# A change to a kernel

A Trainium2 kernel in Tile. Each change is traced through the code before it is run; then its result is given, and at the end why.

## The inputs

From the reference program:

~~~python
D_MODEL = 1024
BATCH = 1
SEQ = 512
DEPTH = 2
N_MIXERS = 2
EPS = 1e-6
SSM_EXPAND = 2
SSM_D_INNER = SSM_EXPAND * D_MODEL
SSM_HEAD_DIM = 64
SSM_HEADS = SSM_D_INNER // SSM_HEAD_DIM
SSM_GROUPS = 8
SSM_HEADS_PER_GROUP = SSM_HEADS // SSM_GROUPS
SSM_STATE = 128
SSM_CONV = 4
SSM_CHUNK = 128
SSM_BC_DIM = SSM_GROUPS * SSM_STATE
SSM_CONV_DIM = SSM_D_INNER + 2 * SSM_BC_DIM
SSM_IN_DIM = SSM_D_INNER + SSM_CONV_DIM + SSM_HEADS
ATT_HEAD_DIM = 64
ATT_Q_HEADS = D_MODEL // ATT_HEAD_DIM
ATT_KV_HEADS = 4
ATT_GQA = ATT_Q_HEADS // ATT_KV_HEADS
ATT_WIDTH = ATT_Q_HEADS * ATT_HEAD_DIM
ATT_KV_WIDTH = ATT_KV_HEADS * ATT_HEAD_DIM
ATT_IN_DIM = 2 * ATT_WIDTH + 2 * ATT_KV_WIDTH
WINDOW = 128
ATT_BLOCK = 128
ROPE_THETA = 500000.0
ROPE_DIM = ATT_HEAD_DIM // 4
N_SSM_LAYERS = (DEPTH + 1) // 2
N_ATT_LAYERS = DEPTH // 2
CHUNK = 64
D_CONV = D_MODEL // 2
N_CONV_GROUPS = 4
CONV_WIDTH = 31
D_POOL = D_MODEL // 2
POOL_WINDOWS = (2, 4, 8, 16)
HG_HEADS = 8
HG_DV = HG_DK
def setup_inputs(seed=0):
    out = dict(first_inputs(seed))
    for name, value in second_inputs(seed + 1).items():
        if name != "x":
            out[name + "_2"] = value
    return out
def setup_inputs(seed=0):
    import zlib
    import numpy as np
    out = dict(_drawn_inputs(seed))
    spreads = {}
    factors = {'att_sinks': 6.453,
     'cp_dw_b_2': 8.0,
     'cp_ln_g_2': 3.464,
     'cp_ln_b_2': 8.0,
     'cp_pool_scale_2': 2.769,
     'hg_gn_g_2': 3.843}
    for name, (base, spread) in spreads.items():
        noise = np.random.default_rng([zlib.crc32(name.encode()), seed]).standard_normal(out[name].shape)
        drawn = base * np.exp(spread * noise) if base else spread * noise
        out[name] = __import__('jax').numpy.asarray(drawn.astype(out[name].dtype))
    for name, factor in factors.items():
        out[name] = (out[name] * factor).astype(out[name].dtype)
    return out
~~~

## The kernel

This version passes the check below. Parts that the changes do not touch are left out, as marked.

~~~python
from contextlib import ExitStack
import numpy as np
import concourse.bass as bass
import concourse.tile as tile
from concourse import mybir
from concourse.bass_utils import run_bass_kernel_spmd
F32 = mybir.dt.float32
F32R = mybir.dt.float32r
AF = mybir.ActivationFunctionType
ALU = mybir.AluOpType
AX = mybir.AxisListType
PSUM = bass.MemoryType.PSUM
P = 128
T = 512
NK = 8
NEG = -1.0e30
class Ctx:
    def layer(self, es, name, products):
        lp = es.enter_context(self.tc.tile_pool(name=name, bufs=1))
        self.ps = es.enter_context(self.tc.tile_pool(name="p" + name, bufs=products, space=PSUM))
        self.bufs = {"mm": products, "tr": 2, "ln": 1}
        return lp, self.ps
class Weights:
    def __init__(self, cx):
        self.cx = cx
        self.chunks = []
        self.pool = set()
        self.raw = {}
# ... lines 29 to 31 left out
        self.at = 0
    def add(self, ap, n, pool=False):
        if pool:
            self.pool.add(len(self.chunks))
        self.chunks.append((ap, n))
    def _dma(self):
        ap, n = self.chunks[self.nd]
        t = self.cx.wp.tile([P, 2048], F32, tag="raw", name="raw", bufs=2)
        self.cx.nc.sync.dma_start(out=t[:, :n], in_=ap)
        self.raw[self.nd] = t
        self.nd += 1
    def _split(self):
# ... lines 44 to 47 left out
        for j in range(0, n, 1024):
            m = min(1024, n - j)
            h = self.cx.wp.tile([P, 1024], F32R, tag="wh", name="wh", bufs=4)
            l = self.cx.wp.tile([P, 1024], F32R, tag="wl", name="wl", bufs=4)
# ... lines 52 to 56 left out
            out.append((h, l))
# ... lines 58 to 65 left out
    def next(self, ahead=2):
        self.prefetch(ahead)
        got = self.parts.pop(self.at)
        self.at += 1
        return got
def mm3(cx, out, wh, wl, xh, xl, start, stop):
    mm = cx.nc.tensor.matmul
    mm(out=out, lhsT=wh, rhs=xh, start=start, stop=False)
    mm(out=out, lhsT=wh, rhs=xl, start=False, stop=False)
    mm(out=out, lhsT=wl, rhs=xh, start=False, stop=stop)
def mmk(cx, out, w, nk, xs, k0=0, first=True, last=True, m=P, a=0, half=None):
    h, l = w
    t = slice(None) if half is None else slice(256 * half, 256 * half + 256)
    for j in range(nk):
        s = slice((a + j) * m, (a + j + 1) * m)
        xh, xl = xs[k0 + j]
        mm3(cx, out, h[:, s], l[:, s], xh[:, t], xl[:, t], first and j == 0, last and j == nk - 1)
def outer(cx, outs, ws, xs, half=None):
    for k in range(NK):
        for o, w in zip(outs, ws):
            o_ = o if half is None else o[:, 256 * half : 256 * half + 256]
            mmk(cx, o_, w, 1, xs, k, k == 0, k == NK - 1, a=k, half=half)
def split_scaled(cx, hi, lo, x, g):
    nc = cx.nc
    nc.scalar.activation(out=hi, in_=x, func=AF.Copy, scale=g)
    nc.vector.scalar_tensor_tensor(
        out=lo, in0=x, scalar=g, in1=hi.bitcast(F32), op0=ALU.mult, op1=ALU.subtract
    )
def split(cx, hi, lo, x):
    nc = cx.nc
    nc.scalar.copy(hi, x)
    nc.vector.tensor_tensor(out=lo, in0=x, in1=hi.bitcast(F32), op=ALU.subtract)
def xpair(cx, k):
    hi = cx.cp.tile([P, T], F32R, tag=f"xh{k}", name=f"xh{k}")
    lo = cx.cp.tile([P, T], F32R, tag=f"xl{k}", name=f"xl{k}")
    return hi, lo
class Norm:
    def __init__(self, cx, n, dim, add):
        self.cx, self.n, self.dim, self.eng = cx, n, dim, add
        self.i = 0
        self.acc = cx.tp.tile([P, T], F32, tag="acc", name="acc", bufs=1)
# ... lines 107 to 109 left out
    def add(self, x, t=slice(0, T), final=None):
        cx, nc = self.cx, self.cx.nc
        final = self.i == self.n - 1 if final is None else final
        if self.i == 0:
            nc.scalar.square(self.acc[:, t], x)
        else:
            sq = cx.tp.tile([P, T], F32, tag="sq", name="sq", bufs=2)
            nc.scalar.square(sq[:, t], x)
            if final:
                self.last = sq
            else:
                self.eng.tensor_tensor(out=self.acc[:, t], in0=self.acc[:, t], in1=sq[:, t], op=ALU.add)
        self.i += 1
    def sums(self, half=None, tag="mm"):
        cx, nc = self.cx, self.cx.nc
        c0, n = (0, 4) if half is None else (2 * half, 2)
        ps = cx.ps.tile([P, T], F32, tag=tag, name="ss", bufs=cx.bufs[tag])
        terms = [t for t in (self.acc, self.last) if t is not None]
# ... lines 128 to 133 left out
        cs = slice(c0, c0 + n)
# ... lines 135 to 142 left out
        nc.gpsimd.tensor_tensor(out=r, in0=v, in1=cx.mhalf[:, :n], op=ALU.pow)
        self.dg = cx.tp.tile([P, 4, P], F32, tag="sq", name="dg", bufs=2)
# ... lines 145 to 150 left out
    def spread(self, half=None, tag="mm"):
        cx = self.cx
        n = 4 if half is None else 2
        ps2 = cx.ps.tile([P, T], F32, tag=tag, name="rsb", bufs=cx.bufs[tag])
        cx.nc.tensor.matmul(out=ps2[:, : n * P], lhsT=cx.ones, rhs=self.dg[:, :n], start=True, stop=True)
        return ps2
    def finish(self, tag="mm"):
        self.sums(tag=tag)
        return self.spread(tag=tag)
class Normed:
    def __init__(self, cx, gain):
        self.cx, self.gain = cx, gain
        self.xs = [xpair(cx, k) for k in range(NK)]
        self.rs = cx.cp.tile([P, T], F32, tag="rs", name="rs")
        self.norm = Norm(cx, NK, 1024, cx.nc.vector)
    def split(self, k, t=slice(0, T)):
        hi, lo = self.xs[k]
        split_scaled(self.cx, hi[:, t], lo[:, t], self.cx.X[k][:, t], self.gain(k))
    def split_all(self):
        for k in range(NK):
# ... lines 171 to 177 stand in the diff
        self.cx.nc.scalar.copy(self.rs, self.norm.spread(tag=tag))
def mamba(cx):
    nc, sp = cx.nc, cx.sp
    with ExitStack() as es:
        lp, ps = cx.layer(es, "l0", 3)
        nm = Normed(cx, lambda k: cx.v("pre_norm", k))
        xs, rs = nm.xs, nm.rs
        nm.split_all()
        H2 = 64
        (w,) = cx.w.next()
        ww = list(cx.w.next())
        pd = ps.tile([P, T], F32, tag="mm", name="pd")
        px = ps.tile([P, T], F32, tag="mm", name="pu")
        for k in range(NK):
# ... lines 192 to 199 stand in the diff
            where = {"sa": "z0", "sb": "z0", "sc": "z1", "sd": "z1", "dt": "hs", "acs": "hs"}[tag]
            return lp.tile([H2, T], F32, tag=where, name=tag, bufs=2)
        x_ = small("sa")
        nc.vector.tensor_tensor(out=x_, in0=pd[:H2], in1=rs[:H2], op=ALU.mult)
        nc.vector.tensor_scalar(
            out=x_, in0=x_, scalar1=cx.v("dt_bias", 0, H2), scalar2=None, op0=ALU.add
# ... lines 206 to 234 left out
        for c in range(4):
            s = slice(c * P, (c + 1) * P)
# ... lines 237 to 247 left out
        nc.gpsimd.dma_start(out=R[64:72], in_=cx.I["selc"])
# ... lines 249 to 260 left out
        for c in range(3):
            s = slice(c * P, (c + 1) * P)
# ... lines 263 to 278 left out
        def token_rows():
            pt = ps.tile([P, T], F32, tag="tr", name="pt", bufs=2)
# ... lines 281 to 290 left out
        G = [dict() for _ in range(8)]
        def conv(g, which, w, vt):
            if w is None:
                pu = (px, px1)[vt]
            else:
                pu = ps.tile([P, T], F32, tag="mm", name="pu")
                mmk(cx, pu, w, NK, xs)
            u = lp.tile([P, T], F32, tag="u", name="u", bufs=2)
            nc.vector.tensor_tensor(out=u, in0=pu, in1=rs, op=ALU.mult)
            o = lp.tile([P, T], F32, tag=which, name=which, bufs=2)
            nc.scalar.activation(
                out=o, in_=u, func=AF.Identity, scale=cx.v("conv_w", 4 * vt + 3), bias=cx.v("conv_b", vt)
            )
            for j in (2, 1, 0):
                d = 3 - j
                nc.vector.scalar_tensor_tensor(
                    out=o[:, d:], in0=u[:, : T - d], scalar=cx.v("conv_w", 4 * vt + j), in1=o[:, d:],
                    op0=ALU.mult, op1=ALU.add,
                )
            nc.scalar.activation(out=o, in_=o, func=AF.Silu)
            G[g][which] = o
        def gate(g, i, w):
            pu = ps.tile([P, T], F32, tag="mm", name="pu")
            mmk(cx, pu, w, NK, xs)
            o = lp.tile([P, T], F32, tag=f"z{i}", name=f"z{i}", bufs=2)
            nc.vector.tensor_tensor(out=o, in0=pu, in1=rs, op=ALU.mult)
            nc.scalar.activation(out=o, in_=o, func=AF.Silu)
            G[g][f"z{i}"] = o
        def inputs(g, i, w):
            if i < 2:
                conv(g, f"x{i}", w, 2 * g + i)
            elif i == 2:
                conv(g, "B", w, 16 + g)
            elif i == 3:
                conv(g, "C", w, 24 + g)
            else:
                gate(g, i - 4, w)
        def tokens(g, i):
            d = G[g]
            p_ = ps.tile([P, T], F32, tag="tr", name="tr", bufs=2)
            for c in range(4):
                s = slice(c * P, (c + 1) * P)
# ... lines 333 to 337 left out
            h = slice(2 * i, 2 * i + 2)
# ... lines 339 to 350 left out
        def scores(g):
            d = G[g]
            p_ = ps.tile([P, T], F32, tag="cb", name="cb", bufs=1)
            for c in range(4):
                s = slice(c * P, (c + 1) * P)
                nc.tensor.matmul(out=p_[:, s], lhsT=d["B"][:, s], rhs=d["C"][:, s], start=True, stop=True)
            d["cb"] = p_
            d["lt"] = lp.tile([72, 6, P], F32R, tag="lt", name="lt", bufs=2)
            nc.gpsimd.dma_start(out=d["lt"][0:64], in_=cx.I["selh"][:, g])
            nc.gpsimd.dma_start(out=d["lt"][64:72, 0:4], in_=scr[:, 4 * g : 4 * g + 4])
        def btok(g):
            d = G[g]
            p_ = ps.tile([P, T], F32, tag="tr", name="tr", bufs=2)
            for c in range(3):
                s = slice(c * P, (c + 1) * P)
# ... lines 366 to 368 left out
        def states(g):
# ... lines 370 to 372 left out
            for c in range(3):
                p_ = ps.tile([P, T], F32, tag="tr", name="st", bufs=2)
# ... lines 375 to 388 left out
        def decays(g, h):
            d = G[g]
            p_ = ps.tile([P, T], F32, tag="seg", name="seg", bufs=1)
            nc.tensor.matmul(out=p_, lhsT=d["lt"][:, h], rhs=R, start=True, stop=False)
# ... lines 393 to 397 left out
            nc.vector.tensor_tensor(out=m, in0=m, in1=d["cb"], op=ALU.mult)
            d[h] = m
        def diagonal(g, h):
# ... lines 401 to 404 left out
            for c in range(4):
                s = slice(c * P, (c + 1) * P)
# ... lines 407 to 409 left out
        def finish(g, i):
            d = G[g]
            t = 2 * g + i
            pe = ps.tile([P, T], F32, tag="tr", name="eb", bufs=2)
# ... lines 414 to 419 left out
            po = ps.tile([P, T], F32, tag="tr", name="yo", bufs=2)
            for c in range(3):
                s = slice(c * P, (c + 1) * P)
                nc.tensor.matmul(
                    out=po[:, s], lhsT=d["hs"][:, c, 64 * h0 : 64 * h0 + 128],
                    rhs=d["C"][:, (c + 1) * P : (c + 2) * P], start=True, stop=True,
                )
            nc.vector.tensor_tensor(out=eb, in0=eb, in1=po[:, :384], op=ALU.mult)
# ... lines 428 to 436 left out
        def gained(n):
            for t in range(len(ys), n):
                tag = ("xh" if t < 8 else "xl") + str(t % 8)
                hi = cx.cp.tile([P, T], F32R, tag=tag, name=f"yh{t}")
                lo = lp.tile([P, T], F32R, tag="y", name=f"yl{t}", bufs=17)
                split_scaled(cx, hi, lo, Y[t], cx.v("gate_norm", t))
                ys.append((hi, lo))
        out = []
        def early(i):
            if i % 2 == 0:
                w = cx.w.next()
                p_ = ps.tile([P, T], F32, tag="mm", name="po")
                out.append((p_, w))
                mmk(cx, p_, w[0], 8, ys, 0, True, False)
            else:
                p_, w = out[-1]
                mmk(cx, p_, w[1], 6, ys, 8, False, False)
        for g in range(9):
            for i in range(6):
                if g == 0 and i < 2:
                    inputs(0, i, None)
                elif g < 8:
                    if not ww:
                        ww = list(cx.w.next())
                    inputs(g, i, ww.pop(0))
# ... lines 462 to 491 left out
        for p_, w in out:
            mmk(cx, p_, w[1], 2, ys, 14, False, True, a=6)
        rsy = lp.tile([P, T], F32, tag="z0", name="rsy", bufs=2)
        nc.scalar.copy(rsy, ny.finish(tag="tr"))
        def product(m, p_):
            if m < 2:
                return out[m][0]
            p_ = ps.tile([P, T], F32, tag="mm", name="po")
            for i, w in enumerate(cx.w.next()):
                mmk(cx, p_, w, 8, ys, 8 * i, i == 0, i == 1)
            return p_
        return post_norm(cx, lp, 0, product, rsy, ["x0", "x0", "x1", "x1", "B", "B", "C", "C"], {})
def post_norm(cx, lp, layer, product, rsy, tags, bufs):
    nc = cx.nc
    norm = Norm(cx, NK, 1024, nc.vector)
    out = []
    for m in range(NK):
        p_ = product(m, None)
        o = lp.tile([P, T], F32, tag=tags[m], name=f"o{m}", bufs=bufs.get(tags[m], 2))
        if rsy is not None:
# ... lines 512 to 514 left out
        norm.add(o)
        out.append(o)
    cx.w.prefetch(1)
    norm.sums()
    cx.w.prefetch(2)
    rp = cx.tp.tile([P, T], F32, tag="sq", name="rp", bufs=2)
    nc.scalar.copy(rp, norm.spread())
    name, col = (("pre_norm", 8), ("norm_mix", 0))[layer]
    nm = Normed(cx, lambda k: cx.v(name, col + k))
    for m in range(NK):
# ... lines 525 to 527 left out
        nc.vector.tensor_tensor(out=cx.X[m], in0=cx.X[m], in1=out[m], op=ALU.add)
        nm.split(m)
    return nm
def rope_tables(cx, lp):
    nc = cx.nc
    TWO_PI_INV = 0.15915494309189535
    MAGIC = 12582912.0
# ... lines 535 to 543 stand in the diff
    nc.vector.tensor_scalar(out=k, in0=ang, scalar1=TWO_PI_INV, scalar2=MAGIC, op0=ALU.mult, op1=ALU.add)
    nc.vector.tensor_scalar(out=k, in0=k, scalar1=MAGIC, scalar2=None, op0=ALU.subtract)
    for c in (C1, C2, C3):
        nc.vector.scalar_tensor_tensor(out=ang, in0=k, scalar=-c, in1=ang, op0=ALU.mult, op1=ALU.add)
    nc.vector.tensor_scalar(
        out=ang, in0=ang, scalar1=3.1415925, scalar2=-3.1415925, op0=ALU.min, op1=ALU.max
    )
    nc.scalar.activation(out=sinT, in_=ang, func=AF.Sin)
    nc.vector.tensor_scalar(out=sinT, in0=sinT, scalar1=cx.v("sgn", 0), scalar2=None, op0=ALU.mult)
    nc.scalar.activation(out=cosT, in_=ang, func=AF.Sin, scale=0.5)
# ... lines 554 to 556 left out
def attention(cx, nm):
    nc, sp = cx.nc, cx.sp
    with ExitStack() as es:
        lp, ps = cx.layer(es, "l1", 3)
        cx.amask = lp.tile([P, 2, 256], F32, tag="amask", name="amask")
        nc.gpsimd.dma_start(out=cx.amask, in_=cx.I["amask"])
        cosT, sinT = rope_tables(cx, lp)
        xs, rs = nm.xs, nm.rs
# ... lines 565 to 572 stand in the diff
        def value(half):
            pv = ps.tile([P, T], F32, tag="sc", name="pv", bufs=2)
            for b in range(2):
                c = 2 * half + b
                for k in range(NK):
                    h, l = ww[k // 4]
                    s = slice(256 * (k % 4), 256 * (k % 4) + 256)
                    xh, xl = (x[:, c * P : (c + 1) * P] for x in xs[k])
# ... lines 581 to 588 left out
        nm.spread("tr")
# ... lines 590 to 593 left out
        def rope(pq):
            q = lp.tile([P, T], F32, tag="qr", name="qr", bufs=2)
# ... lines 596 to 602 left out
        for j in range(2):
            kr = rope(first[j])
            for r in (0, 64):
                own, other = slice(r, r + 64), slice(64 - r, 128 - r)
# ... lines 607 to 618 left out
                KH.append(kh)
                KL.append(kl)
        D = [dict() for _ in range(8)]
        OS = [None] * 8
        def product(w):
            p_ = ps.tile([P, T], F32, tag="mm", name="pq")
            mmk(cx, p_, w, NK, xs)
            return p_
        def query(t, pq):
# ... lines 628 to 630 left out
            for r in (0, 64):
                own, other = slice(r, r + 64), slice(64 - r, 128 - r)
# ... lines 633 to 637 left out
                d["q"].append(qs)
# ... lines 639 to 645 left out
        def score(t, n):
# ... lines 647 to 652 left out
            for i in range(2):
                kv = 2 * (t // 4) + i
                ks = slice(n * P, n * P + 256)
# ... lines 656 to 663 left out
            d["p"].append(pt)
        def softmax(t):
            d = D[t]
            nm = sp.tile([P, 8], F32, tag="nm", name="nm")
            nc.vector.tensor_scalar(out=nm, in0=d["m"], scalar1=-1.0, scalar2=None, op0=ALU.mult)
            se = sp.tile([P, 8], F32, tag="se", name="se")
            for n in range(4):
                for i in range(2):
                    c = 2 * n + i
                    nc.scalar.activation(
                        out=d["p"][n][:, i], in_=d["p"][n][:, i], func=AF.Exp, bias=nm[:, c : c + 1],
# ... lines 675 to 678 left out
            nc.vector.tensor_tensor(
                out=es_.rearrange("p (n i) -> p n i", i=2), in0=nm.rearrange("p (n i) -> p n i", i=2),
# ... lines 681 to 686 left out
        def values(t):
            d = D[t]
            po = ps.tile([P, T], F32, tag="po", name="po", bufs=1)
            for n in range(4):
# ... lines 691 to 697 left out
                tr = ps.tile([P, 2, 2, P], F32, tag="tr", name="tr", bufs=2)
                pT = lp.tile([P, 2, 2, P], F32, tag="pT", name="pT", bufs=2)
                for i in range(2):
                    for b in range(b0, 2):
                        nc.tensor.transpose(tr[:, b, i], pt[:, i, b * P : (b + 1) * P], cx.ident)
                nc.scalar.copy(pT[:, b0:], tr[:, b0:])
                for b in range(b0, 2):
                    for i in range(2):
                        kv = 2 * (t // 4) + i
                        nc.tensor.matmul(
                            out=po[64 * i : 64 * i + 64, n * P : (n + 1) * P],
# ... lines 709 to 712 left out
            nc.vector.tensor_tensor(out=o, in0=po, in1=d["g"], op=ALU.mult)
            hi = lp.tile([P, T], F32R, tag=f"oh{t}", name=f"oh{t}")
            lo = lp.tile([P, T], F32R, tag=f"ol{t}", name=f"ol{t}")
            split(cx, hi, lo, o)
            OS[t] = (hi, lo)
        query(0, first[2])
        gate(0, first[3])
        for t in range(1, 9):
# ... lines 721 to 723 left out
            if t < 8:
                w = cx.w.next()
# ... lines 726 to 731 left out
        ww = []
        def output(m, _):
            if m % 2 == 0:
                ww[:] = cx.w.next()
            p_ = ps.tile([P, T], F32, tag="mm", name="po")
            mmk(cx, p_, ww[m % 2], NK, OS)
            return p_
        return post_norm(cx, lp, 1, output, None, ["p", "p", "p", "p", "p", "p", "qs0", "qs0"], {"p": 6})
def residual(cx, m, p_):
    cx.nc.vector.tensor_tensor(out=cx.X[m], in0=p_, in1=cx.X[m], op=ALU.add)
def ffn(cx, layer):
    nc = cx.nc
    with ExitStack() as es:
        lp, ps = cx.layer(es, f"ffn{layer}", 8)
        nm = Normed(cx, lambda k: cx.v("norm_ffn", 8 * layer + k))
        nm.split_all()
        xs, rs = nm.xs, nm.rs
        us = []
        def gated(m, pb, pa):
# ... lines 751 to 756 left out
            hi = lp.tile([P, T], F32R, tag=f"uh{m}", name=f"uh{m}")
            lo = lp.tile([P, T], F32R, tag=f"ul{m}", name=f"ul{m}")
            split(cx, hi, lo, b)
            us.append((hi, lo))
        for m in range(22):
            wb, wa = cx.w.next()
# ... lines 763 to 770 stand in the diff
            mmk(cx, pa, wa, NK, xs)
            if m == 1:
                nm.spread()
                gated(0, *held)
            gated(m, pb, pa)
        for m in range(NK):
            p_ = ps.tile([P, T], F32, tag="mm", name="po")
            for i in range(2):
                w0, w1 = cx.w.next()
                mmk(cx, p_, w0, 8, us, 11 * i, i == 0, False)
# ... lines 781 to 787 stand in the diff
        lp, ps = cx.layer(es, "l2", 5)
# ... lines 789 to 803 stand in the diff
        n = 4 * 31
        tp = cx.vt[:, cx.at["dw_w"] : cx.at["dw_w"] + n]
        th = lp.tile([P, n], F32R, tag="th", name="th")
        nc.vector.tensor_copy(th, tp)
        th = th.bitcast(F32)
        tl = lp.tile([P, n], F32, tag="tl", name="tl")
        nc.vector.tensor_tensor(out=tl, in0=tp, in1=th, op=ALU.subtract)
# ... lines 811 to 823 stand in the diff
                    nc.vector.tensor_scalar(
                        out=a, in0=av[:, j : j + T], scalar1=cx.v("dw_w", 31 * i + j), scalar2=cx.v("dw_b", i),
                        op0=ALU.mult, op1=ALU.add,
                    )
                else:
                    nc.vector.scalar_tensor_tensor(
                        out=a, in0=av[:, j : j + T], scalar=cx.v("dw_w", 31 * i + j), in1=a,
                        op0=ALU.mult, op1=ALU.add,
                    )
            A[i] = a
            d["g"] = g
        def conv_pe(i):
            d = D[i]
# ... lines 837 to 844 stand in the diff
            nc.vector.tensor_tensor(out=A[i], in0=pc, in1=A[i], op=ALU.add)
            nc.vector.tensor_tensor(out=A[i], in0=d["g"], in1=A[i], op=ALU.add)
        def glu(i):
            if i < 3:
                pv, pg = first[2 * i : 2 * i + 2]
            else:
                ww = cx.w.next()
                pv = ps.tile([P, T], F32, tag="mm", name="pv")
                mmk(cx, pv, ww[0], NK, xs)
                pg = ps.tile([P, T], F32, tag="mm", name="pg")
                mmk(cx, pg, ww[1], NK, xs)
            d = D[i]
            av = lp.tile([P, PAD + T], F32, tag=f"av{i}", name="av")
            d["av"] = av
            nc.gpsimd.memset(av[:, :PAD], 0.0)
            g = lp.tile([P, T], F32, tag="g", name="g", bufs=2)
            nc.vector.tensor_tensor(out=g, in0=pg, in1=rs, op=ALU.mult)
            nc.scalar.activation(out=g, in_=g, func=AF.Sigmoid)
            nc.vector.tensor_tensor(out=av[:, PAD:], in0=pv, in1=rs, op=ALU.mult)
            nc.vector.tensor_tensor(out=av[:, PAD:], in0=av[:, PAD:], in1=g, op=ALU.mult)
# ... lines 865 to 882 stand in the diff
            for e in range(g + 1):
# ... lines 884 to 890 stand in the diff
            nc.vector.scalar_tensor_tensor(
                out=u, in0=s, scalar=1.0 / n, in1=u, op0=ALU.mult, op1=ALU.subtract
            )
# ... lines 894 to 906 stand in the diff
            p_ = ps.tile([P, T], F32, tag="mm", name="pp")
            mm3(cx, p_, w[0][:, g * P : (g + 1) * P], w[1][:, g * P : (g + 1) * P], *dd[g], True, True)
            hi = lp.tile([P, T], F32R, tag=f"ph{g}", name=f"ph{g}")
# ... lines 910 to 925 stand in the diff
        norm = Norm(cx, 4, 512, nc.vector)
        for i in range(4):
            nc.vector.scalar_tensor_tensor(
                out=A[i], in0=pm, scalar=-1.0 / 512, in1=A[i], op0=ALU.mult, op1=ALU.add
            )
            norm.add(A[i])
        rl = norm.finish(tag="ln")
        aa = []
        for i in range(4):
            nc.vector.scalar_tensor_tensor(
# ... lines 936 to 945 stand in the diff
    nc, sp = cx.nc, cx.sp
    U8 = mybir.dt.uint8
    with ExitStack() as es:
        lp, ps = cx.layer(es, "l3", 3)
        nm = Normed(cx, lambda k: cx.v("norm_mix", 8 + k))
        nm.split_all()
# ... lines 952 to 959 stand in the diff
            mmk(cx, p_, w, NK, xs)
            first.append(p_)
        nm.spread("tr")
        msk = lp.tile([P, 7, 256], U8, tag="msk", name="msk")
        eye = lp.tile([P, T], U8, tag="eye", name="eye")
        lv = lp.tile([P, 7, 64], F32, tag="w0", name="lv", bufs=1)
        nc.gpsimd.dma_start(out=lv, in_=cx.I["lvl"])
# ... lines 967 to 973 left out
        for i in range(2):
            t = lp.tile([P, T], F32, tag=f"A{i}", name=f"A{i}")
            nc.gpsimd.memset(t, 0.0)
            AA.append(t)
# ... lines 978 to 980 left out
        l0 = cx.vt[:, cx.at["lb"] : cx.at["lb"] + 8]
# ... lines 982 to 1000 left out
        def project(w):
            p_ = ps.tile([P, T], F32, tag="mm", name="pz")
            mmk(cx, p_, w, NK, xs)
# ... lines 1004 to 1015 left out
        def forget(h, w):
            p_ = first[h] if h < 4 else project(w)
# ... lines 1018 to 1037 left out
        def value(j, ww):
            V = lp.tile([P, 4, 256], F32, tag="V", name="V", bufs=2)
            for half in range(2):
                pv = ps.tile([P, T], F32, tag="mm", name="pv")
                for i in range(2):
                    c = 2 * half + i
                    for k in range(NK):
                        h, l = ww[k // 4]
                        s = slice(256 * (k % 4), 256 * (k % 4) + 256)
                        xh, xl = (x[:, c * P : (c + 1) * P] for x in xs[k])
# ... lines 1048 to 1078 left out
        def diagonal(h):
# ... lines 1080 to 1082 left out
            for c in range(4):
                s = slice(c * P, (c + 1) * P)
                nc.tensor.matmul(out=p_[:, s], lhsT=d["k"][:, s], rhs=d["q"][:, s], start=True, stop=True)
            nc.vector.copy_predicated(d["A"], eye, p_)
        def states(h):
# ... lines 1088 to 1091 left out
            for c in range(3):
                s = slice(c * P, (c + 1) * P)
# ... lines 1094 to 1098 left out
            p_ = ps.tile([P, T], F32, tag="tr", name="tr", bufs=2)
            for c in range(3):
                s = slice(c * P, (c + 1) * P)
# ... lines 1102 to 1104 left out
            p2 = ps.tile([P, T], F32, tag="tr", name="st", bufs=2)
            for c in range(3):
                s = slice(c * P, (c + 1) * P)
# ... lines 1108 to 1119 left out
        def output(h):
            d = D[h]
            po = ps.tile([P, T], F32, tag="po", name="po", bufs=1)
            for c in range(4):
                s = slice(c * P, (c + 1) * P)
                if c:
                    z = slice((c - 1) * P, c * P)
                    nc.tensor.matmul(out=po[:, s], lhsT=d["S"][:, z], rhs=d["qe"][:, z], start=True, stop=False)
# ... lines 1128 to 1130 left out
            sq = cx.tp.tile([P, T], F32, tag="sq", name="sq", bufs=2)
            nc.scalar.square(sq, o)
            p2 = ps.tile([P, T], F32, tag="tr", name="ss", bufs=2)
# ... lines 1134 to 1140 left out
            hi = lp.tile([P, T], F32R, tag=f"oh{h}", name=f"oh{h}")
            lo = lp.tile([P, T], F32R, tag=f"G{h}", name=f"ol{h}")
# ... lines 1143 to 1145 left out
        def gates(j):
            ww = cx.w.next()
# ... lines 1148 to 1161 left out
        def heads(j):
# ... lines 1163 to 1165 left out
            ww = cx.w.next()
# ... lines 1167 to 1175 left out
        for j in range(4):
            ww = cx.w.next() if j > 1 else (None, None)
            for i in range(2):
                forget(2 * j + i, ww[i])
# ... lines 1180 to 1197 left out
        ww = []
        for m in range(NK):
            if m % 2 == 0:
                ww = cx.w.next()
            p_ = ps.tile([P, T], F32, tag="mm", name="po")
            mmk(cx, p_, ww[m % 2], NK, OS)
            residual(cx, m, p_)
def final_norm(cx, out):
    nc = cx.nc
    with ExitStack() as es:
        cx.layer(es, "end", 2)
        norm = Norm(cx, NK, 1024, nc.vector)
        for k in range(NK):
            norm.add(cx.X[k])
        r = norm.finish()
        for k in range(NK):
            nc.vector.scalar_tensor_tensor(
                out=cx.X[k], in0=cx.X[k], scalar=cx.v("final", k), in1=r, op0=ALU.mult, op1=ALU.mult
            )
            nc.sync.dma_start(out=out[k], in_=cx.X[k])
class Vectors:
    def __init__(self):
        self.at, self.cols, self.n = {}, [], 0
    def add(self, name, a):
        self.at[name] = self.n
        self.cols.append(a)
        self.n += a.shape[1]
# ... lines 1225 to 1229 left out
def constants():
# ... lines 1231 to 1244 left out
    first = band & (j[None] >= P)
    amask = np.where(np.stack([first, band], axis=1), f(0), f(NEG)).astype(f)
# ... lines 1247 to 1250 left out
    return {
        "amask": amask,
        "lvl": lvl,
        "cst": np.concatenate([ident, np.ones((P, P), f), negm], axis=1),
# ... lines 1255 to 1259 left out
def pack(inp):
# ... lines 1261 to 1267 left out
    zz, xx, bb, cc, dd = np.split(w, [2048, 4096, 5120, 6144], axis=1)
    order = []
    for g in range(8):
        s2, s1 = slice(256 * g, 256 * g + 256), slice(P * g, P * g + P)
        order += [xx[:, s2], bb[:, s1], cc[:, s1], zz[:, s2]]
    d["w0dt"] = np.concatenate([dd, dd], axis=1).reshape(NK, P, 64).transpose(1, 0, 2).reshape(P, T)
# ... lines 1274 to 1305 left out
    vec.add("final", columns(a["final_g_2"]))
    w = tiles_k(a["cp_w_in_2"][0])
    d["w2in"] = pairs(np.concatenate([np.stack([w[0:4], w[4:8]], axis=1).reshape(8, P, 1024), w[8:12]]))
    d["w2pool"] = a["cp_pool_w_2"][0].transpose(1, 0, 2).reshape(P, T)
    w = a["cp_w_out_2"][0]
    quads = lambda t: t.reshape(2, 4, P, T).transpose(0, 2, 1, 3).reshape(2, P, 2048)
    d["w2out"] = np.concatenate([quads(tiles_k(w[512:])), quads(tiles_k(w[:512]))])
# ... lines 1313 to 1337 left out
def build(tc, I, O, vec, layers=(0, 1, 2, 3)):
    cx = Ctx()
    cx.tc, cx.nc, cx.I = tc, tc.nc, I
    nc = tc.nc
    with ExitStack() as es:
        pool = lambda **k: es.enter_context(tc.tile_pool(**k))
        cx.cp = pool(name="cp", bufs=1)
        cx.wp = pool(name="wp", bufs=1)
        cx.tp = pool(name="tp", bufs=2)
# ... lines 1347 to 1363 stand in the diff
        cx.vt, cx.at = vt, vec.at
        cx.w = Weights(cx)
        if 0 in layers:
            cx.w.add(I["w0dt"], 512)
            for i in range(2):
                cx.w.add(I["w0in"][0][:, 1024 * i : 1024 * i + 1024], 1024)
            for i in range(1, 24):
                cx.w.add(I["w0in"][i], 2048)
            for i in range(8):
                cx.w.add(I["w0out"][i], 2048)
        if 1 in layers:
            for ap in (I["w1kv"][0], I["w1qg"][0], I["w1kv"][1], *(I["w1qg"][i] for i in range(1, 8))):
                cx.w.add(ap, 2048)
            for i in range(4):
                cx.w.add(I["w1out"][i], 2048)
        def add_ffn(l):
            for i in range(22):
                cx.w.add(I[f"wf{l}"][i], 2048)
            for i in range(16):
# ... lines 1383 to 1392 stand in the diff
                cx.w.add(I["w3in"][i], 2048)
            for i in range(4):
                cx.w.add(I["w3out"][i], 2048)
            add_ffn(1)
        cx.X = []
        for k in range(NK):
            t = cp.tile([P, T], F32, tag=f"x{k}", name=f"x{k}")
            nc.sync.dma_start(out=t, in_=I["xT"][k])
# ... lines 1401 to 1406 stand in the diff
            return n
        nm = None
        if 0 in layers:
            nm = mamba(cx)
        if 1 in layers:
            nm = attention(cx, nm or entry("pre_norm", 8))
        if 2 in layers:
            conv_pool(cx, nm or entry("norm_mix", 0))
# ... lines 1415 to 1419 left out
        else:
            for k in range(NK):
                nc.sync.dma_start(out=O["out"][k], in_=cx.X[k])
# ... lines 1423 to 1435 left out
~~~

## The check

Each version is built for the chip and then run in the instruction-level simulator with its race detector on. The run must end, and the outputs must be finite and agree with the reference within bounds. A version can fail by a data race, a semaphore race, a deadlock, NaN or inf, wrong values, a read of memory that it has not written, or a refusal by the build. The simulator fills memory that was never written with NaN and refuses most reads of bytes that still belong to an earlier tile. Tile gives a tile its slot at its first write; tiles of one tag take their slots in the order in which the code first writes them, while other ready work may be reordered; a deadlock over slots is found when the kernel is built.

## Change 1, to the kernel above

~~~diff
--- before.py
+++ after.py
@@ -171,7 +171,7 @@
             self.split(k)
     def factors(self, tag="mm"):
         for k in range(NK):
-            self.norm.add(self.cx.X[k], final=False)
+            self.norm.add(self.cx.X[k])
         self.norm.sums(tag=tag)
         self.rcol = self.norm.r
     def spread(self, tag="mm"):
@@ -192,8 +192,8 @@
             mmk(cx, pd[:H2], w, 1, xs, k, k == 0, k == NK - 1, m=H2, a=k)
             mmk(cx, px, ww[0], 1, xs, k, k == 0, k == NK - 1, a=k)
         ww = list(cx.w.next())
-        nm.factors()
-        px1 = ps.tile([P, T], F32, tag="mm", name="pu")
+        nm.factors("tr")
+        px1 = ps.tile([P, T], F32, tag="cb", name="pu", bufs=1)
         mmk(cx, px1, ww.pop(0), NK, xs)
         nm.spread("tr")
         def small(tag):
@@ -535,9 +535,9 @@
     C1, C2, C3 = 6.28125, 1.93500518798828125e-3, 3.01992452e-7
     cosT = lp.tile([P, T], F32, tag="cosT", name="cosT")
     sinT = lp.tile([P, T], F32, tag="sinT", name="sinT")
-    pi = cx.tp.tile([P, T], mybir.dt.int32, tag="sq", name="pi", bufs=2)
+    pi = lp.tile([P, T], mybir.dt.int32, tag="qr", name="pi", bufs=2)
     nc.gpsimd.dma_start(out=pi, in_=cx.I["positions"].to_broadcast([P, T]))
-    ang = cx.tp.tile([P, T], F32, tag="sq", name="ang", bufs=2)
+    ang = lp.tile([P, T], F32, tag="qr", name="ang", bufs=2)
     nc.vector.tensor_copy(ang, pi)
     nc.vector.tensor_scalar(out=ang, in0=ang, scalar1=cx.v("inv", 0), scalar2=None, op0=ALU.mult)
     k = cosT
@@ -565,8 +565,8 @@
         begin = [*cx.w.next(), *cx.w.next()]
         first = [ps.tile([P, T], F32, tag="mm", name="pq") for _ in range(3)]
         first.append(ps.tile([P, T], F32, tag="po", name="pq", bufs=1))
+        nm.factors("tr")
         outer(cx, first, begin, xs)
-        nm.factors("tr")
         rcol = nm.rcol
         V = lp.tile([P, 4, 256], F32, tag="V", name="V")
         ww = cx.w.next()
@@ -763,8 +763,8 @@
             pb = ps.tile([P, T], F32, tag="mm", name="pb")
             pa = ps.tile([P, T], F32, tag="mm", name="pa")
             if m == 0:
+                nm.factors()
                 outer(cx, [pb, pa], [wb, wa], xs)
-                nm.factors()
                 held = pb, pa
                 continue
             mmk(cx, pb, wb, NK, xs)
@@ -781,7 +781,11 @@
                 mmk(cx, p_, w1, 3, us, 11 * i + 8, False, i == 1)
             residual(cx, m, p_)
 TAPS_PE = 8
-TAPS_POOL = 8
+TAPS_POOL = 4
+CT = 4
+P2 = (2, 3, 4, 5)
+PW = True
+PO = (0, 1)
 def conv_pool(cx, nm):
     nc, sp = cx.nc, cx.sp
     with ExitStack() as es:
@@ -789,15 +793,15 @@
         xs, rs = nm.xs, nm.rs
         begin = [*cx.w.next(), *cx.w.next()]
         first = [ps.tile([P, T], F32, tag="mm", name="pv") for _ in range(4)]
+        nm.factors("ln")
+        nm.spread("ln")
         outer(cx, first, begin, xs)
-        nm.factors("ln")
         late = [cx.w.next()]
         for _ in range(1):
             for w in late[0]:
                 p_ = ps.tile([P, T], F32, tag="conv", name="pv", bufs=2)
                 mmk(cx, p_, w, NK, xs)
                 first.append(p_)
-        nm.spread("ln")
         PAD = 30
         A = [None] * 4
         D = [dict() for _ in range(4)]
@@ -811,13 +815,12 @@
         def conv(i):
             d = D[i]
             av = d["av"]
-            g = None
+            g = lp.tile([P, T], F32, tag=f"gs{i}", name="gs")
             for j in range(TAPS_POOL):
-                t = lp.tile([P, T], F32, tag="ct", name="ct", bufs=4)
+                t = g if j == 0 else lp.tile([P, T], F32, tag="ct", name="ct", bufs=CT)
                 nc.scalar.activation(out=t, in_=av[:, j : j + T], func=AF.Copy, scale=cx.v("dw_w", 31 * i + j))
-                if g is not None:
-                    nc.gpsimd.tensor_tensor(out=t, in0=t, in1=g, op=ALU.add)
-                g = t
+                if j > 0:
+                    nc.gpsimd.tensor_tensor(out=g, in0=g, in1=t, op=ALU.add)
             a = lp.tile([P, T], F32, tag=f"a{i}", name=f"a{i}")
             for j in range(TAPS_POOL, 31 - TAPS_PE):
                 if j == TAPS_POOL:
@@ -837,8 +840,8 @@
             pc = ps.tile([P, T], F32, tag="conv", name="pc", bufs=2)
             for j in range(31 - TAPS_PE, 31):
                 c = slice(31 * i + j, 31 * i + j + 1)
-                dh = lp.tile([P, P], F32R, tag="dh", name="dh", bufs=3)
-                dl = lp.tile([P, P], F32R, tag="dl", name="dl", bufs=3)
+                dh = lp.tile([P, P], F32R, tag="dh", name="dh", bufs=8)
+                dl = lp.tile([P, P], F32R, tag="dl", name="dl", bufs=8)
                 nc.scalar.activation(out=dh, in_=cx.ident, func=AF.Copy, scale=th[:, c])
                 nc.vector.tensor_scalar(out=dl, in0=cx.ident, scalar1=tl[:, c], scalar2=None, op0=ALU.mult)
                 mm3(cx, pc, dh, dl, d["hi"][:, j : j + T], d["lo"][:, j : j + T], j == 31 - TAPS_PE, j == 30)
@@ -865,18 +868,9 @@
             d["hi"] = lp.tile([P, PAD + T], F32R, tag=f"ah{i}", name="ah")
             d["lo"] = lp.tile([P, PAD + T], F32R, tag=f"al{i}", name="al")
             split(cx, d["hi"], d["lo"], av)
-        glu(0)
-        glu(1)
-        conv(0)
-        glu(2)
-        conv(1)
-        glu(3)
-        dd = []
-        for g in range(4):
-            if g % 2 == 0:
-                ww = cx.w.next()
+        def pooling(g, w):
             pu = ps.tile([P, T], F32, tag="mm", name="pu")
-            mmk(cx, pu, ww[g % 2], NK, xs)
+            mmk(cx, pu, w, NK, xs)
             u = lp.tile([P, T], F32, tag="u", name="u", bufs=2)
             nc.vector.tensor_tensor(out=u, in0=pu, in1=rs, op=ALU.mult)
             s = u
@@ -884,7 +878,7 @@
                 n = 1 << e
                 s2 = lp.tile([P, T], F32, tag="s", name="s", bufs=3)
                 nc.gpsimd.tensor_copy(s2[:, :n], s[:, :n])
-                nc.vector.tensor_tensor(out=s2[:, n:], in0=s[:, n:], in1=s[:, : T - n], op=ALU.add)
+                nc.gpsimd.tensor_tensor(out=s2[:, n:], in0=s[:, n:], in1=s[:, : T - n], op=ALU.add)
                 s = s2
             n = 2 << g
             nc.vector.tensor_tensor(out=s[:, :n], in0=s[:, :n], in1=cx.vt[:, cx.at["cnt"] + 16 * g : cx.at["cnt"] + 16 * g + n], op=ALU.mult)
@@ -894,13 +888,23 @@
             hi = lp.tile([P, T], F32R, tag=f"ph{g}", name=f"dh{g}")
             lo = lp.tile([P, T], F32R, tag=f"pl{g}", name=f"dl{g}")
             split(cx, hi, lo, u)
-            dd.append((hi, lo))
-        conv(2)
-        conv_pe(0)
-        conv_pe(1)
-        conv(3)
-        conv_pe(2)
-        conv_pe(3)
+            return hi, lo
+        def out(xs):
+            for h in range(2):
+                ww = cx.w.next()
+                for m in range(4):
+                    p_ = ps.tile([P, T], F32, tag="mm", name="po")
+                    wh, wl = ww[m // 2]
+                    s = slice(512 * (m % 2), 512 * (m % 2) + 512)
+                    mmk(cx, p_, (wh[:, s], wl[:, s]), 4, xs)
+                    residual(cx, 4 * h + m, p_)
+        for i in range(4):
+            glu(i)
+        dd = []
+        for g in range(4):
+            if g % 2 == 0:
+                ww = cx.w.next()
+            dd.append(pooling(g, ww[g % 2]))
         (w,) = cx.w.next()
         pp = []
         for g in range(4):
@@ -910,16 +914,9 @@
             lo = lp.tile([P, T], F32R, tag=f"pl{g}", name=f"pl{g}")
             split_scaled(cx, hi, lo, p_, cx.v("pool_scale", g))
             pp.append((hi, lo))
-        def out(xs):
-            for h in range(2):
-                ww = cx.w.next()
-                for m in range(4):
-                    p_ = ps.tile([P, T], F32, tag="mm", name="po")
-                    wh, wl = ww[m // 2]
-                    s = slice(512 * (m % 2), 512 * (m % 2) + 512)
-                    mmk(cx, p_, (wh[:, s], wl[:, s]), 4, xs)
-                    residual(cx, 4 * h + m, p_)
-        out(pp)
+        for i in range(4):
+            conv(i)
+            conv_pe(i)
         pm = ps.tile([P, T], F32, tag="ln", name="pm", bufs=1)
         for i in range(4):
             nc.tensor.matmul(out=pm, lhsT=cx.ones, rhs=A[i], start=i == 0, stop=i == 3)
@@ -936,10 +933,11 @@
                 out=A[i], in0=A[i], scalar=cx.v("ln_g", i), in1=rl, op0=ALU.mult, op1=ALU.mult
             )
             nc.scalar.activation(out=A[i], in_=A[i], func=AF.Silu, bias=cx.v("ln_b", i))
-            hi = lp.tile([P, T], F32R, tag=f"ch{i}", name=f"ch{i}")
-            lo = lp.tile([P, T], F32R, tag=f"cl{i}", name=f"cl{i}")
+            hi = lp.tile([P, T], F32R, tag=f"ah{i}", name=f"ch{i}")
+            lo = lp.tile([P, T], F32R, tag=f"al{i}", name=f"cl{i}")
             split(cx, hi, lo, A[i])
             aa.append((hi, lo))
+        out(pp)
         out(aa)
 LEVELS = (64, 32, 16, 8, 4, 2, 1)
 def hgrn(cx):
@@ -952,8 +950,8 @@
         xs, rs = nm.xs, nm.rs
         begin = cx.w.next()
         first = [ps.tile([P, T], F32, tag="mm", name="pz") for _ in range(2)]
+        nm.factors("tr")
         outer(cx, first, begin, xs)
-        nm.factors("tr")
         rcol = nm.rcol
         for w in cx.w.next():
             p_ = ps.tile([P, T], F32, tag="G", name="pz", bufs=2)
@@ -1347,17 +1345,16 @@
         cx.sp = pool(name="sp", bufs=2)
         cx.dp = pool(name="dp", bufs=1, space=bass.MemoryType.DRAM)
         cp = cx.cp
+        cx.mhalf = cp.tile([P, 4], F32, tag="mhalf", name="mhalf")
+        nc.vector.memset(cx.mhalf, -0.5)
+        cx.first = cp.tile([P, 4], F32, tag="first", name="first")
+        nc.scalar.square(cx.first, cx.mhalf)
         vt = cp.tile([P, vec.n], F32, tag="vec", name="vec")
         nc.scalar.dma_start(out=vt, in_=I["vec"])
         cst = cp.tile([P, 384], F32, tag="cst", name="cst")
-        nc.scalar.dma_start(out=cst, in_=I["cst"])
         cx.ident, cx.ones = cst[:, 0:P], cst[:, P : 2 * P]
         cr = cp.tile([P, 256], F32R, tag="cr", name="cr")
-        nc.vector.tensor_copy(cr[:, :P], cst[:, 0:P])
-        nc.vector.tensor_copy(cr[:, P:], cst[:, 256:384])
         cx.identr, cx.negm = cr[:, :P], cr[:, P:]
-        cx.mhalf = cp.tile([P, 4], F32, tag="mhalf", name="mhalf")
-        nc.vector.memset(cx.mhalf, -0.5)
         cx.eps = cp.tile([P, 1], F32, tag="eps", name="eps")
         nc.vector.memset(cx.eps, 1e-6)
         cx.v = lambda name, k, rows=P: vt[:rows, vec.at[name] + k : vec.at[name] + k + 1]
@@ -1383,10 +1380,10 @@
                 cx.w.add(I[f"wg{l}"][i], 1408)
         if 2 in layers:
             for i in range(6):
-                cx.w.add(I["w2in"][i], 2048, i in (2, 3, 5))
-            cx.w.add(I["w2pool"], 512)
+                cx.w.add(I["w2in"][i], 2048, i in P2)
+            cx.w.add(I["w2pool"], 512, PW)
             for i in range(4):
-                cx.w.add(I["w2out"][i], 2048, i == 1)
+                cx.w.add(I["w2out"][i], 2048, i in PO)
             add_ffn(0)
         if 3 in layers:
             for i in range(16):
@@ -1401,6 +1398,10 @@
             cx.X.append(t)
             if k < 2:
                 cx.w._dma()
+            if k == 2:
+                nc.sync.dma_start(out=cst, in_=I["cst"])
+                nc.vector.tensor_copy(cr[:, :P], cst[:, 0:P])
+                nc.vector.tensor_copy(cr[:, P:], cst[:, 256:384])
         def entry(name, col):
             n = Normed(cx, lambda k: cx.v(name, col + k))
             n.split_all()
~~~

### Trace

1. The diff, in order.
- `factors`: drops `final=False`, so the eighth square becomes `self.last` (tp tag `sq`, 2 slots).
- mamba: `factors("tr")`; `px1` moves from PSUM tag `mm` to `cb`, 1 slot.
- `rope_tables`: `pi` and `ang` move from tp `sq` to lp `qr`.
- attention, ffn, hgrn: `factors` moves before `outer`. conv_pool: `factors` and `spread` both move before it.
- `TAPS_POOL` 8 to 4; new names `CT`, `P2`, `PW`, `PO`.
- `conv`: accumulator `gs{i}`. `conv_pe`: `dh`/`dl` 3 to 8 slots.
- pooling becomes a function, one add moves to gpsimd; `out`, convolutions and glus are reordered; `ch`/`cl` become `ah`/`al`.
- build: `mhalf` earlier, new `cx.first`, `cst` load and `cr` copies at k == 2; more chunks get the pool flag.

2. `factors`. Is `last` set exactly once, and does anything overwrite it before the sum? `Norm(cx, NK, 1024, ...)` gives n = 8. k=0: square into `acc`. k=1: `sq` in slot 0, added. k=6: `sq` in slot 1, added. k=7: `final` is true, `sq` in slot 0, kept. `terms` takes `acc` and `last`, the path that `post_norm` already feeds with two terms. Lines 128 to 133 are left out. The eight squares are each counted once.

3. Can the two `sq` slots lock? `dg` comes after the k=7 square, and goes to slot 1, whose k=6 square was released by its add. `dg` lives until `spread`'s matmul. The printed lines between `factors` and `spread` in mamba, attention, ffn and hgrn take no third `sq` tile; `pi` and `ang` now stand outside that tag. `last` ends at the sum matmuls, which wait on nothing that `dg` supplies. No cycle.

4. mamba PSUM. `factors("tr")` writes `ss` in `tr`, and `spread("tr")` writes `rsb` in `tr`, with 2 slots and `cx.bufs["tr"]` = 2. `px1` is `[P, T]` fp32, 2048 bytes, one bank. Does `cb` with one slot lock against `scores(0)`? `px1` is last read in `conv` by `pu = (px, px1)[vt]` with g=0, i=1, vt=1, through `tensor_tensor(out=u, in0=pu, in1=rs...)`. `scores(0)` needs `d["B"]` and `d["C"]`, made by inputs i=2 and 3, so its first write comes after that read in code. `mm` now holds only `pd` and `px` of three. Its bank count is not increased, as `cb` existed with `bufs=1`. Closed by the release after i=1.

5. rope. `pi` is int32 `[P, T]`, 2048 bytes, the size of `q` in `qr`. The DMA writes `pi`, `tensor_copy(ang, pi)` reads it; `ang` is read last by the printed cosine activation, lines 554 to 556 being left out. The first `rope(first[0])` takes the third `qr` tile and waits only for `pi`'s reader. No later tile is needed by those readers, so the tag drains.

6. Moved `factors`. ffn: `pb` and `pa` are made by `tile()` first, yet `ss` is written first in tag `mm`, 8 slots; a slot is given at first write, so `ss`, `pb`, `pa` take three. At m=1 `held`, `pb`, `pa` and `rsb` make five at most. attention: mm 3, po 1, sc 2, tr 2 is 8 banks, and `ss` takes `tr`. hgrn also uses `tr`. `factors` reads `cx.X`, which earlier residual adds have written in code order; `outer` supplies it nothing.

7. conv_pool start. `ss` then `rsb` share `ln` with one slot: `ss` must be released before `rsb`. The statistic is read inside `sums`, which precedes `spread`; the visible `r` is an SBUF operand of gpsimd `pow`. `rs` is then copied, before any glu reads it. Banks: mm 5, conv 2, ln 1, in all 8.

8. `conv(i)`. j=0: ACT writes `g` itself. j=1, 2, 3: ACT writes `ct`, gpsimd adds it into `g`. Vector then runs j=4 to 22, with j=4 initialising `a` with the bias; `conv_pe` runs 23 to 30. 4 + 19 + 8 = 31 taps, each once. `g = g + t` in place is elementwise at equal addresses. All operands are SBUF, legal for gpsimd. `d["g"]` is set before `conv_pe(i)` reads it.

9. Order and banks. All four glus run first: i=0 and 1 read `first[0:4]` in `mm`, i=2 reads `first[4:6]` in `conv`, i=3 makes two in `mm`, and the fifth slot plus glu(0)'s releases serve them. `conv_pe(0)` then takes a `conv` slot freed by glu(2). Each `pc` is read by its own Vector add. Eight `dh`/`dl` slots match eight taps; the next call waits for matmuls already issued in code.

10. Pooling on gpsimd. For g=3, e=0..3, n=1, 2, 4, 8: the copy fills columns [0,n), the add [n,512), from `s[:, n:]` and `s[:, :T-n]`, both 512-n long. Does one Pool instruction read what another core wrote? Shifts lie along the free axis, and the Trainium skill's GPSIMD page warns only of partitions of a different core. Each core stays in its own 16. `s` has 3 slots and the chain needs two.

11. Weight order. Consumption is w2in 0 to 5, w2pool, w2out 0 to 3, the same sequence of `next()`. `out(pp)` now follows the convolutions but still precedes `out(aa)`, so pp gets the first two w2out chunks. The w2pool pair is consumed by four `mm3` before the convolutions. Prefetched w2out parts wait for no slot that the convolutions need. The pool flag on a 512 chunk meets left-out lines 44 to 56; the printed loop gives m = 512.

12. Reuse of `ah{i}`/`al{i}`. Last readers of `d["hi"]`, `d["lo"]` are the eight taps of `conv_pe(i)`, whose result feeds `A[i]`, then the mean and the new `hi`. Width 512 fits 542. `pp` stays in `ph`/`pl`, which nobody rewrites. `ln`: `pm`, then `ss`, then `rl`, each after the former's readers. Residual adds touch `X`, not `A`, so delaying `out(pp)` changes no norm.

13. Space in conv_pool: gs adds 8192 bytes, dh/dl 5·2·512 = 5120, ch/cl free 8·2048 = 16384. A net fall of 3072.

14. build. `mhalf` is set before `square(cx.first, cx.mhalf)`; `first` has no reader. `cst` is loaded at k=2 and both `cr` copies follow it; the loop always reaches k=2. The slices `cx.ident`, `cx.ones`, `cx.identr` are only views, and their printed users stand in the layers, after the loop. Two `_dma` calls remain.

15. Weighing. No step ended in a failure. The riskiest new access is `px1` in the single `cb` bank, closed by its read in `conv` before `scores(0)`; next is `last` in `sq`, closed by the two-slot count. Residual doubt lies in the left-out weight split and `sums`. The forecast is that the version passes.

Verdict before the run: it passes the check (chance of passing: 88 in 100).

### Result

The version passed the check.

## Why change 1 passed

A near version deadlocked:

~~~text
DeadlockException: Deadlock detected!
Tile lt_1231 (needed by I-1232, InstDMACopy from kernel.py::359) is waiting for a slot of tag 'lt' (without tag= or offset=, a tile's tag is its name) of pool 'l0' (bufs=2); all of that tag's slots are held by lt_565, lt_897.
Tile ss_264 (needed by I-265, InstMatmult from kernel.py::130) is waiting for a slot of tag 'mm' of pool 'pl0' (bufs=3); all of that tag's slots are held by pd_158, pu_159, pu_218.
Tile wh_443 (needed by I-445, InstTensorCopy from kernel.py::52) is waiting for a slot of tag 'wh' (without tag= or offset=, a tile's tag is its name) of pool 'wp' (bufs=4); all of that tag's slots are held by wh_210, wh_214, wh_367, wh_371.
[cut]
~~~

From that version to this one (the hunks that bear on the fault; 13 others are left out):

~~~diff
--- before.py
+++ after.py
@@ -193,7 +193,7 @@
             mmk(cx, px, ww[0], 1, xs, k, k == 0, k == NK - 1, a=k)
         ww = list(cx.w.next())
-        px1 = ps.tile([P, T], F32, tag="mm", name="pu")
+        nm.factors("tr")
+        px1 = ps.tile([P, T], F32, tag="cb", name="pu", bufs=1)
         mmk(cx, px1, ww.pop(0), NK, xs)
-        nm.factors()
         nm.spread("tr")
         def small(tag):
~~~

The place most easily broken is the start of `mamba`, where PSUM tag `mm` has three slots. `pd` and `px` are read only by multiplies with `rs`, and `rs` comes from `nm.spread("tr")`, which reads the `dg` made in `sums` from `ss`. So `ss` must get a slot while both are live.

The near version wrote `px1` in `mm` and then called `nm.factors()`, whose default tag is also `mm`. The message shows this: `ss_264` waits for `mm`, held by `pd_158`, `pu_159` and `pu_218`. `px1` too is freed only by a multiply with `rs`, so the wait closes on itself. The `lt` and `wh` waits are likely work stalled behind it.

Here `nm.factors("tr")` puts `ss` in `tr`, which has two slots and no holder waiting on `rs`. That line alone breaks this cycle. `px1` in `cb` also leaves a third `mm` slot, and is read in `conv` before `scores(0)` writes `cb`.

The kernel before the change kept `nm.factors()` in `mm`, but ahead of `px1`, so `ss` took the third slot and released it. The rule comes from the message and the slot rules of the check: a slot is taken at first write, in code order within a tag. The build finds the cycle.

On a chip. No chip run of this version is shown, and a pass in the simulator leaves that open.

The trace in hindsight. The forecast was right. Step 4 decided it: `ss` and `rsb` go to `tr`, `px1` to `cb`, and "`mm` now holds only `pd` and `px` of three". It did not say that `pd` and `px` cannot be released before `rs` exists, which is the cycle at stake. Step 15 accordingly ranks `px1` in `cb` first and leaves out `ss`.

The recounts hold: 19 Vector taps, 5 `mm` tiles at most at m=1 of ffn, and 8192 + 5120 - 16384 = -3072 bytes.

Steps 2 and 7 rested on left-out lines of `sums`, step 5 on the end of `rope_tables`, step 11 on the weight split. The pass settles these doubts for the checker only.

To carry over. When a change moves a statistics tile or a product between PSUM tags, or reorders their first writes, count the tiles of that tag that have a reader which needs the statistic. Counting those first written before it, one slot must remain for the tile that produces it, or it must use a tag that no such tile fills.
